# A change to a kernel

A Trainium2 kernel in Tile. Each change is traced through the code before it is run; then its result is given, and at the end why.

## The inputs

From the reference program:

~~~python
D_MODEL = 2048
BATCH = 1
SEQ = 256
DEPTH = 1
HEAD_DIM = 128
N_FOX = 6
N_SB = 6
N_MEM = 4
N_MEM_TOK = 256
D_FF = 5632
CONV_W = 3
BLOCK_Q = 128
N_BRANCH = 3
EPS = 1e-6
FOX_W = N_FOX * HEAD_DIM
SB_W = N_SB * HEAD_DIM
MEM_W = N_MEM * HEAD_DIM
IN_COLS = 3 * FOX_W + N_FOX + 3 * SB_W + MEM_W + N_BRANCH * D_MODEL
kernel_name = 'fox_stickbreak_memory_gated_hybrid'
_drawn_inputs = setup_inputs
def setup_inputs(seed: int = 0) -> dict:
    key = jax.random.key(seed)
    ks = jax.random.split(key, 24)
    f32 = jnp.float32
    nrm = lambda k, shape, fan_in: jax.random.normal(k, shape, f32) * (fan_in ** -0.5)
    gain = lambda k, shape: 1.0 + 0.05 * jax.random.normal(k, shape, f32)
    x = jax.random.normal(ks[0], (BATCH, SEQ, D_MODEL), f32)
    mem = jax.random.normal(ks[1], (BATCH, N_MEM_TOK, D_MODEL), f32)
    b_forget = (jnp.linspace(1.0, 6.0, N_FOX, dtype=f32)[None, :]
                + 0.1 * jax.random.normal(ks[4], (DEPTH, N_FOX), f32))
    return {
        'x': x,
        'mem': mem,
        'g_mix': gain(ks[2], (DEPTH, D_MODEL)),
        'w_in': nrm(ks[3], (DEPTH, D_MODEL, IN_COLS), D_MODEL),
        'b_forget': b_forget,
        'g_q_fox': gain(ks[5], (DEPTH, HEAD_DIM)),
        'g_k_fox': gain(ks[6], (DEPTH, HEAD_DIM)),
        'g_mem': gain(ks[7], (DEPTH, D_MODEL)),
        'w_mem_kv': nrm(ks[8], (DEPTH, D_MODEL, 2 * MEM_W), D_MODEL),
        'g_q_mem': gain(ks[9], (DEPTH, HEAD_DIM)),
        'g_k_mem': gain(ks[10], (DEPTH, HEAD_DIM)),
        'w_br_fox': nrm(ks[11], (DEPTH, FOX_W, D_MODEL), FOX_W),
        'w_br_sb': nrm(ks[12], (DEPTH, SB_W, D_MODEL), SB_W),
        'w_br_mem': nrm(ks[13], (DEPTH, MEM_W, D_MODEL), MEM_W),
        'b_gate': 0.01 * jax.random.normal(ks[14], (DEPTH, N_BRANCH, D_MODEL), f32),
        'w_out': nrm(ks[15], (DEPTH, D_MODEL, D_MODEL), D_MODEL),
        'g_ffn': gain(ks[16], (DEPTH, D_MODEL)),
        'w_up': nrm(ks[17], (DEPTH, D_MODEL, 2 * D_FF), D_MODEL),
        'conv_w': nrm(ks[18], (DEPTH, CONV_W, 2 * D_FF), CONV_W),
        'conv_b': 0.01 * jax.random.normal(ks[19], (DEPTH, 2 * D_FF), f32),
        'w_down': nrm(ks[20], (DEPTH, D_FF, D_MODEL), D_FF),
    }
def setup_inputs(seed=0):
    import zlib
    import numpy as np
    out = dict(_drawn_inputs(seed))
    spreads = {}
    factors = {'g_q_fox': 6.513,
     'g_k_fox': 7.273,
     'g_mem': 8.0,
     'g_q_mem': 8.0,
     'g_k_mem': 8.0,
     'b_gate': 8.0,
     'conv_b': 29.339,
     'g_ffn': 5.923}
    for name, (base, spread) in spreads.items():
        noise = np.random.default_rng([zlib.crc32(name.encode()), seed]).standard_normal(out[name].shape)
        drawn = base * np.exp(spread * noise) if base else spread * noise
        out[name] = __import__('jax').numpy.asarray(drawn.astype(out[name].dtype))
    for name, factor in factors.items():
        out[name] = (out[name] * factor).astype(out[name].dtype)
    return out
~~~

## The kernel

This version passes the check below.

~~~python
from collections import deque
from contextlib import ExitStack
import concourse.bass as bass
import concourse.tile as tile
from concourse import mybir
from concourse.masks import make_identity
from concourse._compat import with_exitstack
F32 = mybir.dt.float32
F32R = mybir.dt.float32r
AF = mybir.ActivationFunctionType
ALU = mybir.AluOpType
AX = mybir.AxisListType
P = 128
S = 256
NT = S // P
D = 2048
KT = D // P
HD = 128
N_FOX, N_SB, N_MEM = 6, 6, 4
FOX_W, SB_W, MEM_W = N_FOX * HD, N_SB * HD, N_MEM * HD
D_FF = 5632
FT = D_FF // P
EPS = 1e-6
SCALE = HD ** -0.5
NEG = -3.0e38
C_LOGIT = 3 * FOX_W
C_SB = C_LOGIT + N_FOX
C_MQ = C_SB + 3 * SB_W
C_GATE = C_MQ + MEM_W
PIECE = 1024
WBUFS = 4
SBUFS = 3
BLOCKS = 15
WINDOW = 2
@with_exitstack
def hybrid_block(
    ctx: ExitStack,
    tc: tile.TileContext,
    x: bass.AP,
    mem: bass.AP,
    g_mix: bass.AP,
    w_in: bass.AP,
    b_forget: bass.AP,
    g_q_fox: bass.AP,
    g_k_fox: bass.AP,
    g_mem: bass.AP,
    w_mem_kv: bass.AP,
    g_q_mem: bass.AP,
    g_k_mem: bass.AP,
    w_br_fox: bass.AP,
    w_br_sb: bass.AP,
    w_br_mem: bass.AP,
    b_gate: bass.AP,
    w_out: bass.AP,
    g_ffn: bass.AP,
    w_up: bass.AP,
    conv_w: bass.AP,
    conv_b: bass.AP,
    w_down: bass.AP,
    out: bass.AP,
):
    nc = tc.nc
    nc.scalar.preload_act_table_set("natural_log_exp_and_others")
    cst = ctx.enter_context(tc.tile_pool(name="cst", bufs=1))
    wp = ctx.enter_context(tc.tile_pool(name="wp", bufs=WBUFS))
    xt_pool = ctx.enter_context(tc.tile_pool(name="xt_pool", bufs=1))
    sm = ctx.enter_context(tc.tile_pool(name="sm", bufs=4))
    pp = ctx.enter_context(tc.tile_pool(name="pp", bufs=8, space=bass.MemoryType.PSUM))
    def bank(name):
        return pp.tile([P, 512], F32, tag="bank", name=name)
    waiting, active = deque(), []
    def later(gen):
        waiting.append(gen)
    def tick():
        while waiting and len(active) < WINDOW:
            active.append([waiting.popleft(), 0])
        for a in list(active):
            if a[1] > 0:
                a[1] -= 1
                continue
            try:
                a[1] = next(a[0]) or 0
            except StopIteration:
                active.remove(a)
    issued = set()
    def until(*names):
        while not issued.issuperset(names):
            yield
    def finish():
        while waiting or active:
            tick()
    def piece(src, a, n, name):
        raw = wp.tile([P, PIECE], F32, tag="raw", name=f"raw_{name}")
        hi = wp.tile([P, PIECE], F32R, tag="hi", bufs=SBUFS, name=f"hi_{name}")
        lo = wp.tile([P, PIECE], F32R, tag="lo", bufs=SBUFS, name=f"lo_{name}")
        m = a * n
        nc.sync.dma_start(raw[:, :m].rearrange("p (a n) -> p a n", a=a), src)
        nc.scalar.copy(hi[:, :m], raw[:, :m])
        nc.vector.tensor_tensor(lo[:, :m], raw[:, :m], hi[:, :m].bitcast(F32), ALU.subtract)
        return (
            hi[:, :m].rearrange("p (a n) -> p a n", a=a),
            lo[:, :m].rearrange("p (a n) -> p a n", a=a),
        )
    def product(x_of, w, nk, n0, n, name, before=None, first_step=2):
        ps = [bank(f"{name}_{t}") for t in range(NT)]
        wv = w.rearrange("(k p) n -> p k n", p=P)
        k = 0
        while k < nk:
            a = min(first_step if k < 2 else 2, nk - k)
            wh, wl = piece(wv[:, k : k + a, n0 : n0 + n], a, n, f"{name}_{k}")
            if before is not None:
                before(k)
            for j in range(a):
                first, last = k + j == 0, k + j == nk - 1
                xk = x_of(k + j)
                for t in range(NT):
                    xh = xk[:, t * P : (t + 1) * P]
                    xl = xk[:, S + t * P : S + (t + 1) * P]
                    o = ps[t][:, :n]
                    nc.tensor.matmul(o, lhsT=xh, rhs=wh[:, j, :], start=first, stop=False)
                    nc.tensor.matmul(o, lhsT=xl, rhs=wh[:, j, :], start=False, stop=False)
                    nc.tensor.matmul(o, lhsT=xh, rhs=wl[:, j, :], start=False, stop=last)
            tick()
            k += a
        return ps
    def split_to(dst, src, g=None):
        if g is None:
            nc.scalar.copy(dst[:, :S], src)
            nc.vector.tensor_tensor(dst[:, S:], src, dst[:, :S].bitcast(F32), ALU.subtract)
        else:
            nc.scalar.activation(dst[:, :S], src, AF.Copy, scale=g)
            nc.vector.scalar_tensor_tensor(
                dst[:, S:], src, g, dst[:, :S].bitcast(F32), ALU.mult, ALU.subtract
            )
    def transposed(dst, src, g, k, name):
        ps = bank(f"{name}_{k}")
        for j in range(2):
            for t in range(NT):
                nc.tensor.transpose(
                    ps[:, j * S + t * P : j * S + (t + 1) * P], src[:, t, (k + j) * P : (k + j + 1) * P], ident
                )
        for j in range(2):
            split_to(dst[:, k + j, :], ps[:, j * S : (j + 1) * S], g(k + j))
    ident = cst.tile([P, P], F32, name="ident")
    make_identity(nc, ident)
    xres = cst.tile([P, NT, D], F32, name="xres")
    xv = x[0].rearrange("(t p) d -> p t d", p=P)
    mv = mem[0].rearrange("(t p) d -> p t d", p=P)
    memres = xt_pool.tile([P, NT, D], F32, tag="xt", name="memres")
    def load_rows(q, srcs, name):
        n = sum(r for _, r in srcs)
        rows = cst.tile([n, P], F32, name=f"rows_{name}")
        at_row = 0
        for src, r in srcs:
            q.dma_start(rows[at_row : at_row + r, :], src)
            at_row += r
        return rows
    def to_columns(rows, dst, name):
        n = rows.shape[0]
        ps = bank(f"cols_{name}")
        nc.tensor.transpose(ps[:, :n], rows, ident[:n, :n])
        nc.vector.tensor_copy(dst, ps[:, :n])
    tiles_of = lambda g: g.rearrange("(k p) -> k p", p=P)
    def mem_piece(k):
        nc.sync.dma_start(memres[:, :, k * P : (k + 2) * P], mv[:, :, k * P : (k + 2) * P])
    rows_mem = load_rows(nc.scalar, [(tiles_of(g_mem[0]), KT)], "mem")
    mem_piece(0)
    rows_mix = load_rows(
        nc.scalar,
        [(tiles_of(g_mix[0]), KT), (tiles_of(g_ffn[0]), KT)] + [(g, 1) for g in (g_q_fox, g_k_fox, g_q_mem, g_k_mem)],
        "mix",
    )
    bfor = cst.tile([P, N_FOX], F32, name="bfor")
    nc.scalar.dma_start(bfor, b_forget[0].partition_broadcast(P))
    taps_rows = [load_rows(nc.scalar, [(tiles_of(r), 2 * FT)], f"taps{j}")
                 for j, r in enumerate((conv_w[0, 0], conv_w[0, 1], conv_w[0, 2], conv_b[0]))]
    ones = cst.tile([P, P], F32, name="ones")
    nc.gpsimd.memset(ones, 1.0)
    upto = cst.tile([P, P], F32, name="upto")
    nc.gpsimd.affine_select(
        upto, ones, pattern=[[1, P]], compare_op=ALU.is_ge, fill=0.0, base=0, channel_multiplier=-1
    )
    after = cst.tile([P, P], F32, name="after")
    nc.gpsimd.affine_select(
        after, ones, pattern=[[-1, P]], compare_op=ALU.is_gt, fill=0.0, base=0, channel_multiplier=1
    )
    qscale = cst.tile([P, 1], F32, name="qscale")
    nc.vector.memset(qscale, SCALE)
    gmem_c = cst.tile([P, KT], F32, name="gmem_c")
    to_columns(rows_mem, gmem_c, "mem")
    gmix_c = cst.tile([P, 2 * KT + 4], F32, name="gmix_c")
    gmem = lambda k: gmem_c[:, k : k + 1]
    gmix = lambda k: gmix_c[:, k : k + 1]
    gffn = lambda k: gmix_c[:, KT + k : KT + k + 1]
    gh = cst.tile([P, 4], F32, name="gh")
    taps = cst.tile([P, 4, 2 * FT], F32, name="taps")
    def constants():
        to_columns(rows_mix, gmix_c, "mix")
        for c, s in enumerate((SCALE, 1.0, SCALE, 1.0)):
            nc.vector.tensor_scalar_mul(gh[:, c : c + 1], gmix_c[:, 2 * KT + c : 2 * KT + c + 1], s)
        yield
        for j in range(4):
            to_columns(taps_rows[j], taps[:, j], f"taps{j}")
            yield
    def rsqrt_mean(dst, ss, n, count, name):
        a = sm.tile([P, 16], F32, tag="nwa", name=f"nwa_{name}")
        t = sm.tile([P, 16], F32, tag="nwt", name=f"nwt_{name}")
        y = sm.tile([P, 16], F32, tag="nwy", name=f"nwy_{name}")
        a, t, y = a[:, :n], t[:, :n], y[:, :n]
        nc.vector.tensor_scalar(a, ss, 1.0 / count, EPS, ALU.mult, ALU.add)
        nc.scalar.activation(t, a, AF.Ln)
        nc.scalar.activation(y, t, AF.Exp, scale=-0.5)
        nc.vector.tensor_tensor(t, y, y, ALU.mult)
        nc.vector.scalar_tensor_tensor(t, t, -0.5, a, ALU.mult, ALU.mult)
        nc.vector.scalar_tensor_tensor(dst, t, 1.5, y, ALU.add, ALU.mult)
    def square_part(ss, src, n, name):
        for t in range(NT):
            junk = sm.tile([P, 512], F32, tag="junk", bufs=2, name=f"junk_{name}_{t}_{n}")
            nc.scalar.activation(
                junk, src[:, t, n * 512 : (n + 1) * 512], AF.Square, accum_out=ss[:, t, n : n + 1]
            )
    def row_rstd(dst, ss, name):
        tot = sm.tile([P, NT], F32, tag="tot", name=f"tot_{name}")
        nc.vector.tensor_reduce(tot, ss, AX.X, ALU.add)
        rsqrt_mean(dst, tot, NT, D, name)
    rstd = cst.tile([P, NT], F32, name="rstd")
    rstd_m = cst.tile([P, NT], F32, name="rstd_m")
    rstd_f = cst.tile([P, NT], F32, name="rstd_f")
    ssm = cst.tile([P, NT, 4], F32, name="ssm")
    ssx = cst.tile([P, NT, 4], F32, name="ssx")
    ssf = cst.tile([P, NT, 4], F32, name="ssf")
    mix = ctx.enter_context(ExitStack())
    op = mix.enter_context(tc.tile_pool(name="op", bufs=1))
    bp = mix.enter_context(tc.tile_pool(name="bp", bufs=BLOCKS))
    gp = mix.enter_context(tc.tile_pool(name="gp", bufs=3))
    def block(name, dt=F32):
        return bp.tile([P, 1024], dt, tag="blk", name=name)
    def heads_of(b):
        return b.rearrange("p (h s) -> p h s", h=4)
    def rows_of(b):
        return b.rearrange("p (t n) -> p t n", t=NT)
    def plain_heads(ps, rs, name):
        y = rows_of(block(f"y_{name}"))
        for t in range(NT):
            nc.scalar.activation(y[:, t], ps[t], AF.Copy, scale=rs[:, t : t + 1])
        return y
    def norm_heads(ps, rs, name):
        y = plain_heads(ps, rs, name)
        ss = sm.tile([P, NT * 4], F32, tag="hss", name=f"hss_{name}")
        for t in range(NT):
            sq = sm.tile([P, 512], F32, tag="junk", bufs=2, name=f"sq_{name}_{t}")
            nc.scalar.activation(sq, y[:, t], AF.Square)
            nc.vector.tensor_reduce(
                ss[:, t * 4 : (t + 1) * 4], sq.rearrange("p (h d) -> p h d", h=4), AX.X, ALU.add
            )
        r = sm.tile([P, NT * 4], F32, tag="hr", name=f"hr_{name}")
        rsqrt_mean(r, ss, NT * 4, HD, name)
        for t in range(NT):
            yt = y[:, t].rearrange("p (h d) -> p h d", h=4)
            nc.vector.tensor_tensor(
                yt, yt, r[:, t * 4 : (t + 1) * 4].unsqueeze(2).to_broadcast([P, 4, HD]), ALU.mult
            )
        return y
    def heads_T(y, dst, gs, delay, name):
        yield delay
        for pr in range(2):
            ps = bank(f"hT_{name}_{pr}")
            for j in range(2):
                for t in range(NT):
                    h = 2 * pr + j
                    nc.tensor.transpose(
                        ps[:, j * S + t * P : j * S + (t + 1) * P], y[:, t, h * HD : (h + 1) * HD], ident
                    )
            out_v = dst[:, 2 * pr : 2 * pr + 2].rearrange("p h s -> p (h s)")
            if gs[pr] is None:
                nc.vector.tensor_copy(out_v, ps)
            else:
                nc.vector.tensor_scalar(out_v, ps, gs[pr], None, ALU.mult)
            if pr == 0:
                yield
        issued.add(name)
    memT = op.tile([P, KT, 2 * S], F32R, tag="ot", name="memT")
    transposed(memT, memres, gmem, 0, "mT")
    def next_mem(k):
        if k == 0:
            for kk in range(2, KT, 2):
                mem_piece(kk)
        if k % 2 == 0 and k + 2 < KT:
            transposed(memT, memres, gmem, k + 2, "mT")
    def mem_squares():
        for j in range(4):
            yield 1
            square_part(ssm, memres, j, "m")
        row_rstd(rstd_m, ssm, "m")
    later(mem_squares())
    ps = product(lambda k: memT[:, k], w_mem_kv[0], KT, 0, MEM_W, "mk", before=next_mem, first_step=1)
    for j in range(4):
        c = slice(j * 512, (j + 1) * 512)
        nc.sync.dma_start(xres[:, :, c], xv[:, :, c])
    finish()
    kmT = heads_of(block("kmT"))
    y = norm_heads(ps, rstd_m, "mk")
    xT = xt_pool.tile([P, KT, 2 * S], F32R, tag="xt", name="xT")
    def x_parts():
        for k in range(0, KT, 2):
            transposed(xT, xres, gmix, k, "xT")
            yield
        for j in range(4):
            square_part(ssx, xres, j, "x")
            yield
        row_rstd(rstd, ssx, "x")
    later(constants())
    later(heads_T(y, kmT, (gh[:, 3:4], gh[:, 3:4]), 2, "mk"))
    tick()
    later(x_parts())
    ps = product(lambda k: memT[:, k], w_mem_kv[0], KT, MEM_W, MEM_W, "mv")
    vm = rows_of(block("vm"))
    for t in range(NT):
        nc.scalar.activation(vm[:, t], ps[t], AF.Copy, scale=rstd_m[:, t : t + 1])
    proj = lambda n0, n, name: product(lambda k: xT[:, k], w_in[0], KT, n0, n, name)
    oT = op.tile([P, N_FOX + N_SB + N_MEM, 2 * S], F32R, tag="ot", name="oT")
    def softmax_rows(dst, src, name):
        nm = sm.tile([P, 1], F32, tag="nm", name=f"nm_{name}")
        nc.vector.tensor_reduce(nm, src, AX.X, ALU.max, negate=True)
        rs = sm.tile([P, 1], F32, tag="rs", name=f"rs_{name}")
        nc.scalar.activation(dst, src, AF.Exp, bias=nm, accum_out=rs)
        nc.vector.reciprocal(rs, rs)
        nc.vector.tensor_scalar(dst, dst, rs, None, ALU.mult)
    def weighted(pT, v, h, oh, o):
        c = slice((h % 4) * HD, (h % 4 + 1) * HD)
        vh = v[h // 4]
        nc.tensor.matmul(o[:, :S], lhsT=vh[:, 0, c], rhs=pT[:, :S], start=True, stop=False)
        nc.tensor.matmul(o[:, P:S], lhsT=vh[:, 1, c], rhs=pT[:, S : S + P], start=False, stop=True)
        split_to(oT[:, oh, :], o[:, :S])
    ps = proj(C_MQ, MEM_W, "mq")
    finish()
    qm = heads_of(block("qm"))
    y = norm_heads(ps, rstd, "mq")
    later(heads_T(y, qm, (gh[:, 2:3], gh[:, 2:3]), 2, "mq"))
    def mem_head(h):
        yield from until("mk", "mq")
        b = block(f"sm_{h}")
        s = b[:, : NT * S].rearrange("p (i s) -> p i s", i=NT)
        pT = b[:, NT * S :].rearrange("p (j s) -> p j s", j=NT)
        sp = bank(f"spm_{h}")
        for i in range(NT):
            nc.tensor.matmul(
                sp[:, i * S : (i + 1) * S], lhsT=qm[:, h, i * P : (i + 1) * P], rhs=kmT[:, h], start=True, stop=True
            )
        for i in range(NT):
            softmax_rows(s[:, i], sp[:, i * S : (i + 1) * S], f"m{h}_{i}")
        yield 2
        tp = bank(f"tpm_{h}")
        for i in range(NT):
            for j in range(NT):
                nc.tensor.transpose(tp[:, j * S + i * P : j * S + (i + 1) * P], s[:, i, j * P : (j + 1) * P], ident)
        nc.vector.tensor_copy(b[:, NT * S :], tp)
        yield
        for j in range(NT):
            nc.tensor.matmul(
                sp[:, :S], lhsT=vm[:, j, h * HD : (h + 1) * HD], rhs=pT[:, j], start=j == 0, stop=j == NT - 1
            )
        split_to(oT[:, N_FOX + N_SB + h, :], sp[:, :S])
    qk = [None] * 3
    vf = [None] * 2
    for c in range(3):
        ps = proj(c * 512, 512, f"f{c}")
        qk[c] = heads_of(block(f"qk_fox{c}"))
        y = norm_heads(ps, rstd, f"f{c}")
        gs = [gh[:, 0:1] if 4 * c + 2 * pr < N_FOX else gh[:, 1:2] for pr in range(2)]
        if c == 0:
            for h in range(N_MEM):
                later(mem_head(h))
        later(heads_T(y, qk[c], gs, 2, f"f{c}"))
    ps = proj(1536, 512, "f3")
    vf[0] = rows_of(block("vf0"))
    for t in range(NT):
        nc.scalar.activation(vf[0][:, t], ps[t], AF.Copy, scale=rstd[:, t : t + 1])
    ps = proj(2048, 262, "f4")
    vf[1] = rows_of(block("vf1"))
    fl = cst.tile([P, NT, N_FOX], F32, name="fl")
    for t in range(NT):
        nc.scalar.activation(vf[1][:, t, :256], ps[t][:, :256], AF.Copy, scale=rstd[:, t : t + 1])
        nc.vector.scalar_tensor_tensor(
            fl[:, t], ps[t][:, 256:262], rstd[:, t : t + 1], bfor, ALU.mult, ALU.add
        )
    lf = cst.tile([P, NT, N_FOX], F32, name="lf")
    ab = cst.tile([P, NT, N_FOX], F32, name="ab")
    cq = cst.tile([P, NT, N_FOX], F32, name="cq")
    nc.scalar.activation(ab, fl, AF.Abs)
    nc.scalar.activation(ab, ab, AF.Exp, scale=-1.0)
    nc.scalar.activation(ab, ab, AF.Ln, bias=1.0)
    nc.vector.scalar_tensor_tensor(lf, fl, 0.0, ab, ALU.min, ALU.subtract)
    def running_sums():
        yield 1
        cps = bank("cps")
        nc.tensor.matmul(cps[:, :N_FOX], lhsT=upto, rhs=lf[:, 0], start=True, stop=True)
        nc.tensor.matmul(cps[:, 8 : 8 + N_FOX], lhsT=ones, rhs=lf[:, 0], start=True, stop=False)
        nc.tensor.matmul(cps[:, 8 : 8 + N_FOX], lhsT=upto, rhs=lf[:, 1], start=False, stop=True)
        nc.vector.tensor_copy(cq[:, 0], cps[:, :N_FOX])
        nc.vector.tensor_copy(cq[:, 1], cps[:, 8 : 8 + N_FOX])
        issued.add("sums")
    def fox_head(h):
        yield from until("sums", "f0", "f1", "f2")
        q, k = qk[h // 4][:, h % 4], qk[(N_FOX + h) // 4][:, (N_FOX + h) % 4]
        b = block(f"fx_{h}")
        cb = b[:, :S].rearrange("p (j s) -> p j s", j=NT)
        ck = b[:, S : 2 * S]
        s = (b[:, 2 * S : 2 * S + P], b[:, 2 * S + P : 3 * S + P])
        pT = b[:, : 3 * P]
        nc.vector.tensor_copy(cb, cq[:, :, h : h + 1].to_broadcast([P, NT, P]))
        yield
        A = bank(f"fa_{h}")
        B = bank(f"fb_{h}")
        for j in range(NT):
            nc.tensor.matmul(A[:, j * P : (j + 1) * P], lhsT=cb[:, j], rhs=ident, start=True, stop=True)
        nc.tensor.matmul(B[:, :P], lhsT=q[:, :P], rhs=k[:, :P], start=True, stop=True)
        nc.tensor.matmul(A[:, S:], lhsT=q[:, P:], rhs=k, start=True, stop=True)
        nc.scalar.copy(ck, A[:, :S])
        for i, sp in enumerate((B[:, :P], A[:, S:])):
            nk = (i + 1) * P
            nc.vector.scalar_tensor_tensor(s[i], sp, cq[:, i, h : h + 1], ck[:, :nk], ALU.add, ALU.subtract)
            nc.gpsimd.affine_select(
                s[i][:, nk - P :], s[i][:, nk - P :], pattern=[[-1, P]], compare_op=ALU.is_ge,
                fill=NEG, base=0, channel_multiplier=1,
            )
            softmax_rows(s[i], s[i], f"f{h}_{i}")
        yield 2
        tp = B[:, P:]
        nc.tensor.transpose(tp[:, :P], s[0], ident)
        nc.tensor.transpose(tp[:, P : 2 * P], s[1][:, :P], ident)
        nc.tensor.transpose(tp[:, 2 * P :], s[1][:, P:], ident)
        nc.vector.tensor_copy(pT, tp)
        yield
        weighted(pT, vf, h, h, A)
    later(running_sums())
    for h in range(N_FOX):
        later(fox_head(h))
    qs = [None] * 3
    vs = [None] * 2
    for c in range(3):
        ps = proj(C_SB + c * 512, 512, f"s{c}")
        qs[c] = heads_of(block(f"qk_sb{c}"))
        y = plain_heads(ps, rstd, f"s{c}")
        gs = [qscale if 4 * c + 2 * pr < N_SB else None for pr in range(2)]
        later(heads_T(y, qs[c], gs, 0, f"s{c}"))
    ps = proj(C_SB + 1536, 512, "s3")
    vs[0] = rows_of(block("vs0"))
    for t in range(NT):
        nc.scalar.activation(vs[0][:, t], ps[t], AF.Copy, scale=rstd[:, t : t + 1])
    ps = proj(C_SB + 2048, 256, "s4")
    vs[1] = rows_of(block("vs1"))
    for t in range(NT):
        nc.scalar.activation(vs[1][:, t, :256], ps[t][:, :256], AF.Copy, scale=rstd[:, t : t + 1])
    W3 = 3 * P
    def diagonal(a):
        for c in (0, S):
            nc.gpsimd.affine_select(
                a[:, c : c + P], a[:, c : c + P], pattern=[[1, P]], compare_op=ALU.is_gt,
                fill=0.0, base=0, channel_multiplier=-1,
            )
    def sb_head(h):
        yield from until("s0", "s1", "s2")
        q, k = qs[h // 4][:, h % 4], qs[(N_SB + h) // 4][:, (N_SB + h) % 4]
        b = block(f"sb_{h}")
        lb, l1 = b[:, :W3], b[:, W3 : 2 * W3]
        Z = bank(f"z_{h}")
        z = Z[:, :W3]
        nc.tensor.matmul(z[:, :S], lhsT=k[:, :P], rhs=q, start=True, stop=True)
        nc.tensor.matmul(z[:, S:], lhsT=k[:, P:], rhs=q[:, P:], start=True, stop=True)
        nc.scalar.activation(lb, z, AF.Abs)
        nc.scalar.activation(lb, lb, AF.Exp, scale=-1.0)
        nc.scalar.activation(lb, lb, AF.Ln, bias=1.0)
        nc.vector.scalar_tensor_tensor(lb, z, 0.0, lb, ALU.min, ALU.subtract)
        nc.vector.tensor_tensor(l1, lb, z, ALU.subtract)
        diagonal(l1)
        yield 2
        r = bank(f"r_{h}")
        nc.tensor.matmul(r[:, :S], lhsT=after, rhs=l1[:, :S], start=True, stop=False)
        nc.tensor.matmul(r[:, P:S], lhsT=ones, rhs=l1[:, S:], start=False, stop=True)
        nc.tensor.matmul(r[:, S:W3], lhsT=after, rhs=l1[:, S:], start=True, stop=True)
        nc.vector.tensor_tensor(lb, lb, r[:, :W3], ALU.add)
        nc.scalar.activation(lb, lb, AF.Exp)
        diagonal(lb)
        yield 1
        weighted(lb, vs, h, N_FOX + h, Z)
    for h in range(N_SB):
        later(sb_head(h))
    mT = [None] * (KT // 2)
    branches = ((w_br_fox, 0, N_FOX, 0), (w_br_mem, N_FOX + N_SB, N_MEM, 2), (w_br_sb, N_FOX, N_SB, 1))
    def merged_T(acc, n):
        yield 1
        for pr in range(2):
            m = block(f"mT_{n}_{pr}", F32R).rearrange("p (j s) -> p j s", j=2)
            tp = bank(f"mt_{n}_{pr}")
            for j in range(2):
                for t in range(NT):
                    c = (2 * pr + j) * P
                    nc.tensor.transpose(tp[:, j * S + t * P : j * S + (t + 1) * P], acc[:, t, c : c + P], ident)
            for j in range(2):
                split_to(m[:, j], tp[:, j * S : (j + 1) * S])
            mT[2 * n + pr] = m
            yield
    for n in range(4):
        n0 = n * 512
        gate = []
        for b in range(3):
            bg = gp.tile([P, 512], F32, tag="bg", name=f"bg_{n}_{b}")
            nc.sync.dma_start(bg, b_gate[0, b, n0 : n0 + 512].partition_broadcast(P))
            ps = proj(C_GATE + b * D + n0, 512, f"g{n}_{b}")
            g = rows_of(block(f"g_{n}_{b}"))
            for t in range(NT):
                nc.vector.scalar_tensor_tensor(g[:, t], ps[t], rstd[:, t : t + 1], bg, ALU.mult, ALU.add)
            if n > 0:
                nc.scalar.activation(g, g, AF.Sigmoid)
            gate.append(g)
        if n == 0:
            finish()
            for g in gate:
                nc.scalar.activation(g, g, AF.Sigmoid)
        acc = rows_of(block(f"acc_{n}"))
        for i, (w, k0, nk, b) in enumerate(branches):
            ps = product(lambda k: oT[:, k0 + k], w[0], nk, n0, 512, f"b{n}_{b}")
            for t in range(NT):
                g = gate[b]
                if i == 0:
                    nc.vector.tensor_tensor(acc[:, t], g[:, t], ps[t], ALU.mult)
                else:
                    nc.vector.tensor_tensor(g[:, t], g[:, t], ps[t], ALU.mult)
                    nc.vector.tensor_tensor(acc[:, t], acc[:, t], g[:, t], ALU.add)
        later(merged_T(acc, n))
    hT = xt_pool.tile([P, KT, 2 * S], F32R, tag="xt", name="hT")
    rb = cst.tile([P, NT, P], F32, name="rb")
    rbc = cst.tile([P, S], F32, name="rbc")
    def hidden_T(n):
        yield
        transposed(hT, xres, gffn, 4 * n, "hT")
        transposed(hT, xres, gffn, 4 * n + 2, "hT")
        square_part(ssf, xres, n, "f")
        yield
        if n == 3:
            row_rstd(rstd_f, ssf, "f")
            nc.vector.tensor_copy(rb, rstd_f.unsqueeze(2).to_broadcast([P, NT, P]))
            yield 2
            rp = bank("rp")
            for t in range(NT):
                nc.tensor.matmul(rp[:, t * P : (t + 1) * P], lhsT=rb[:, t], rhs=ident, start=True, stop=True)
            nc.vector.tensor_copy(rbc, rp[:, :S])
    for n in range(4):
        c = slice(n * 512, (n + 1) * 512)
        ps = product(lambda k: mT[k // 2][:, k % 2], w_out[0], KT, n * 512, 512, f"o{n}")
        for t in range(NT):
            nc.vector.tensor_tensor(xres[:, t, c], xres[:, t, c], ps[t], ALU.add)
        later(hidden_T(n))
    mix.close()
    ff = ctx.enter_context(tc.tile_pool(name="ff", bufs=2))
    aT = ff.tile([P, FT, 2 * S], F32R, bufs=1, name="aT")
    upv = w_up[0].rearrange("(k p) n -> p k n", p=P)
    pads = []
    def padded():
        for i in range(2):
            u = ff.tile([P, S + 2], F32, bufs=1, name=f"u_{i}")
            nc.vector.memset(u[:, 0:2], 0.0)
            pads.append(u)
    ys = {}
    def conv(ps, f, s):
        if not pads:
            padded()
        ct = s * FT + f
        cr = ff.tile([P, S], F32, tag="cr", bufs=2, name=f"cr_{f}_{s}")
        nc.scalar.copy(cr, ps[:, S:])
        u = pads[f % 2]
        nc.vector.tensor_tensor(cr, cr, ps[:, :S], ALU.add)
        nc.vector.tensor_tensor(u[:, 2:], cr, rbc, ALU.mult)
        y = ff.tile([P, S], F32, tag="y", bufs=6, name=f"y_{f}_{s}")
        tap = lambda j: taps[:, j, ct : ct + 1]
        nc.scalar.activation(y, u[:, 2:], AF.Identity, scale=tap(2), bias=tap(3))
        nc.vector.scalar_tensor_tensor(y, u[:, 1 : S + 1], tap(1), y, ALU.mult, ALU.add)
        nc.vector.scalar_tensor_tensor(y, u[:, 0:S], tap(0), y, ALU.mult, ALU.add)
        if s == 0:
            nc.scalar.activation(y, y, AF.Silu)
            ys[f] = y
        else:
            g = ys.pop(f)
            nc.vector.tensor_tensor(g, g, y, ALU.mult)
            split_to(aT[:, f, :], g)
        return
        yield
    for f0 in range(0, FT, 4):
        for s in range(2):
            ps = [bank(f"u{f0 + i}_{s}") for i in range(4)]
            c0 = s * D_FF + f0 * P
            for k in range(0, KT, 2):
                hi, lo = piece(upv[:, k : k + 2, c0 : c0 + 512], 2, 512, f"u{f0}_{s}_{k}")
                for j in range(2):
                    first, last = k + j == 0, k + j == KT - 1
                    for i in range(4):
                        c = slice(i * P, (i + 1) * P)
                        nc.tensor.matmul(ps[i], lhsT=hi[:, j, c], rhs=hT[:, k + j, :], start=first, stop=False)
                        nc.tensor.matmul(
                            ps[i][:, :S], lhsT=lo[:, j, c], rhs=hT[:, k + j, :S], start=False, stop=last
                        )
                tick()
            for i in range(4):
                later(conv(ps[i], f0 + i, s))
    ov = out[0].rearrange("(t p) d -> p t d", p=P)
    for n in range(4):
        c = slice(n * 512, (n + 1) * 512)
        ps = product(lambda k: aT[:, k], w_down[0], FT, n * 512, 512, f"d{n}")
        for t in range(NT):
            o = sm.tile([P, 512], F32, tag="junk", bufs=2, name=f"o_{n}_{t}")
            nc.vector.tensor_tensor(o, xres[:, t, c], ps[t], ALU.add)
            nc.scalar.dma_start(ov[:, t, c], o)
_INS = [
    'x', 'mem', 'g_mix', 'w_in', 'b_forget', 'g_q_fox', 'g_k_fox', 'g_mem', 'w_mem_kv', 'g_q_mem', 'g_k_mem',
    'w_br_fox', 'w_br_sb', 'w_br_mem', 'b_gate', 'w_out', 'g_ffn', 'w_up', 'conv_w', 'conv_b', 'w_down',
]
_OUTS = [((1, 256, 2048), 'float32')]
def kernel(**inputs):
    import numpy as _np
    import concourse.bacc as _bacc
    import concourse.tile as _tile
    from concourse import mybir as _mybir
    from concourse.bass_utils import run_bass_kernel_spmd as _run
    nc = _bacc.Bacc("TRN2", target_bir_lowering=False, num_devices=1)
    arrays, args = {}, []
    for name in _INS:
        a = _np.ascontiguousarray(inputs[name])
        arrays[f"in_{name}_dram"] = a
        args.append(nc.dram_tensor(f"in_{name}_dram", a.shape, _mybir.dt.from_np(a.dtype), kind="ExternalInput").ap())
    for i, (shape, dtype) in enumerate(_OUTS):
        dt = _mybir.dt.from_np(_np.dtype(dtype))
        args.append(nc.dram_tensor(f"out_{i}_dram", shape, dt, kind="ExternalOutput").ap())
    with _tile.TileContext(nc) as tc:
        hybrid_block(tc, *args)
    r = _run(nc, [arrays], core_ids=[0])
    got = tuple(r.results[0][f"out_{i}_dram"] for i in range(len(_OUTS)))
    return got[0]
~~~

## The check

Each version is built for the chip and then run in the instruction-level simulator with its race detector on. The run must end, and the outputs must be finite and agree with the reference within bounds. A version can fail by a data race, a semaphore race, a deadlock, NaN or inf, wrong values, a read of memory that it has not written, or a refusal by the build. The simulator fills memory that was never written with NaN and refuses most reads of bytes that still belong to an earlier tile. Tile gives a tile its slot at its first write; tiles of one tag take their slots in the order in which the code first writes them, while other ready work may be reordered; a deadlock over slots is found when the kernel is built. The race detector takes semaphore waits and drains, with what follows from them, as order. Queue order serves between TensorE's matmuls and transposes, except in the row-tile case below; on another engine it does not order a compute instruction's write after an earlier compute instruction's read, whatever the distance. It also counts as data races, when nothing orders them, two engines on one PSUM bank and 32-partition quadrant, reads included; two matmuls from different row tiles of one tiling mode into one bank and quadrant; and two Pool instructions in which different Q7 cores both read or both write the same 16 partitions, the cores being counted from each operand's start partition. A wait on an engine's compute instruction covers its earlier compute instructions. Most reads of SBUF or PSUM bytes last written under another tensor's name are refused, padding included.

## Change 1, to the kernel above

~~~diff
--- before.py
+++ after.py
@@ -29,8 +29,9 @@
 C_GATE = C_MQ + MEM_W
 PIECE = 1024
 WBUFS = 4
-SBUFS = 3
-BLOCKS = 15
+SBUFS = 4
+PINNED = 10
+BLOCKS = 14
 WINDOW = 2
 @with_exitstack
 def hybrid_block(
@@ -89,14 +90,18 @@
     def finish():
         while waiting or active:
             tick()
+    pinned = [True]
+    def pin(ins):
+        if pinned[0]:
+            tc.keep_in_program_order(ins)
     def piece(src, a, n, name):
         raw = wp.tile([P, PIECE], F32, tag="raw", name=f"raw_{name}")
         hi = wp.tile([P, PIECE], F32R, tag="hi", bufs=SBUFS, name=f"hi_{name}")
         lo = wp.tile([P, PIECE], F32R, tag="lo", bufs=SBUFS, name=f"lo_{name}")
         m = a * n
         nc.sync.dma_start(raw[:, :m].rearrange("p (a n) -> p a n", a=a), src)
-        nc.scalar.copy(hi[:, :m], raw[:, :m])
-        nc.vector.tensor_tensor(lo[:, :m], raw[:, :m], hi[:, :m].bitcast(F32), ALU.subtract)
+        pin(nc.scalar.copy(hi[:, :m], raw[:, :m]))
+        pin(nc.vector.tensor_tensor(lo[:, :m], raw[:, :m], hi[:, :m].bitcast(F32), ALU.subtract))
         return (
             hi[:, :m].rearrange("p (a n) -> p a n", a=a),
             lo[:, :m].rearrange("p (a n) -> p a n", a=a),
@@ -110,16 +115,18 @@
             wh, wl = piece(wv[:, k : k + a, n0 : n0 + n], a, n, f"{name}_{k}")
             if before is not None:
                 before(k)
-            for j in range(a):
+            order = [(j, t) for j in range(a) for t in range(NT)]
+            if k + a == nk:
+                order.sort(key=lambda jt: jt[1])
+            for j, t in order:
                 first, last = k + j == 0, k + j == nk - 1
                 xk = x_of(k + j)
-                for t in range(NT):
-                    xh = xk[:, t * P : (t + 1) * P]
-                    xl = xk[:, S + t * P : S + (t + 1) * P]
-                    o = ps[t][:, :n]
-                    nc.tensor.matmul(o, lhsT=xh, rhs=wh[:, j, :], start=first, stop=False)
-                    nc.tensor.matmul(o, lhsT=xl, rhs=wh[:, j, :], start=False, stop=False)
-                    nc.tensor.matmul(o, lhsT=xh, rhs=wl[:, j, :], start=False, stop=last)
+                xh = xk[:, t * P : (t + 1) * P]
+                xl = xk[:, S + t * P : S + (t + 1) * P]
+                o = ps[t][:, :n]
+                nc.tensor.matmul(o, lhsT=xh, rhs=wh[:, j, :], start=first, stop=False)
+                nc.tensor.matmul(o, lhsT=xl, rhs=wh[:, j, :], start=False, stop=False)
+                nc.tensor.matmul(o, lhsT=xh, rhs=wl[:, j, :], start=False, stop=last)
             tick()
             k += a
         return ps
@@ -128,9 +135,11 @@
             nc.scalar.copy(dst[:, :S], src)
             nc.vector.tensor_tensor(dst[:, S:], src, dst[:, :S].bitcast(F32), ALU.subtract)
         else:
-            nc.scalar.activation(dst[:, :S], src, AF.Copy, scale=g)
-            nc.vector.scalar_tensor_tensor(
-                dst[:, S:], src, g, dst[:, :S].bitcast(F32), ALU.mult, ALU.subtract
+            pin(nc.scalar.activation(dst[:, :S], src, AF.Copy, scale=g))
+            pin(
+                nc.vector.scalar_tensor_tensor(
+                    dst[:, S:], src, g, dst[:, :S].bitcast(F32), ALU.mult, ALU.subtract
+                )
             )
     def transposed(dst, src, g, k, name):
         ps = bank(f"{name}_{k}")
@@ -159,21 +168,13 @@
         n = rows.shape[0]
         ps = bank(f"cols_{name}")
         nc.tensor.transpose(ps[:, :n], rows, ident[:n, :n])
-        nc.vector.tensor_copy(dst, ps[:, :n])
+        pin(nc.vector.tensor_copy(dst, ps[:, :n]))
     tiles_of = lambda g: g.rearrange("(k p) -> k p", p=P)
     def mem_piece(k):
         nc.sync.dma_start(memres[:, :, k * P : (k + 2) * P], mv[:, :, k * P : (k + 2) * P])
     rows_mem = load_rows(nc.scalar, [(tiles_of(g_mem[0]), KT)], "mem")
     mem_piece(0)
-    rows_mix = load_rows(
-        nc.scalar,
-        [(tiles_of(g_mix[0]), KT), (tiles_of(g_ffn[0]), KT)] + [(g, 1) for g in (g_q_fox, g_k_fox, g_q_mem, g_k_mem)],
-        "mix",
-    )
     bfor = cst.tile([P, N_FOX], F32, name="bfor")
-    nc.scalar.dma_start(bfor, b_forget[0].partition_broadcast(P))
-    taps_rows = [load_rows(nc.scalar, [(tiles_of(r), 2 * FT)], f"taps{j}")
-                 for j, r in enumerate((conv_w[0, 0], conv_w[0, 1], conv_w[0, 2], conv_b[0]))]
     ones = cst.tile([P, P], F32, name="ones")
     nc.gpsimd.memset(ones, 1.0)
     upto = cst.tile([P, P], F32, name="upto")
@@ -195,12 +196,24 @@
     gh = cst.tile([P, 4], F32, name="gh")
     taps = cst.tile([P, 4, 2 * FT], F32, name="taps")
     def constants():
+        yield 4
+        rows_mix = load_rows(
+            nc.sync,
+            [(tiles_of(g_mix[0]), KT), (tiles_of(g_ffn[0]), KT)]
+            + [(g, 1) for g in (g_q_fox, g_k_fox, g_q_mem, g_k_mem)],
+            "mix",
+        )
+        nc.sync.dma_start(bfor, b_forget[0].partition_broadcast(P))
+        taps_rows = block("taps_rows")[: 2 * FT, : 4 * P].rearrange("c (j p) -> c j p", p=P)
+        nc.sync.dma_start(taps_rows[:, :3], conv_w[0].rearrange("j (c p) -> c j p", p=P))
+        nc.sync.dma_start(taps_rows[:, 3], tiles_of(conv_b[0]))
+        yield 2
         to_columns(rows_mix, gmix_c, "mix")
         for c, s in enumerate((SCALE, 1.0, SCALE, 1.0)):
             nc.vector.tensor_scalar_mul(gh[:, c : c + 1], gmix_c[:, 2 * KT + c : 2 * KT + c + 1], s)
         yield
         for j in range(4):
-            to_columns(taps_rows[j], taps[:, j], f"taps{j}")
+            to_columns(taps_rows[:, j], taps[:, j], f"taps{j}")
             yield
     def rsqrt_mean(dst, ss, n, count, name):
         a = sm.tile([P, 16], F32, tag="nwa", name=f"nwa_{name}")
@@ -216,8 +229,10 @@
     def square_part(ss, src, n, name):
         for t in range(NT):
             junk = sm.tile([P, 512], F32, tag="junk", bufs=2, name=f"junk_{name}_{t}_{n}")
-            nc.scalar.activation(
-                junk, src[:, t, n * 512 : (n + 1) * 512], AF.Square, accum_out=ss[:, t, n : n + 1]
+            tc.keep_in_program_order(
+                nc.scalar.activation(
+                    junk, src[:, t, n * 512 : (n + 1) * 512], AF.Square, accum_out=ss[:, t, n : n + 1]
+                )
             )
     def row_rstd(dst, ss, name):
         tot = sm.tile([P, NT], F32, tag="tot", name=f"tot_{name}")
@@ -280,43 +295,69 @@
                 yield
         issued.add(name)
     memT = op.tile([P, KT, 2 * S], F32R, tag="ot", name="memT")
-    transposed(memT, memres, gmem, 0, "mT")
-    def next_mem(k):
-        if k == 0:
-            for kk in range(2, KT, 2):
-                mem_piece(kk)
-        if k % 2 == 0 and k + 2 < KT:
-            transposed(memT, memres, gmem, k + 2, "mT")
-    def mem_squares():
-        for j in range(4):
-            yield 1
-            square_part(ssm, memres, j, "m")
-        row_rstd(rstd_m, ssm, "m")
-    later(mem_squares())
-    ps = product(lambda k: memT[:, k], w_mem_kv[0], KT, 0, MEM_W, "mk", before=next_mem, first_step=1)
-    for j in range(4):
-        c = slice(j * 512, (j + 1) * 512)
-        nc.sync.dma_start(xres[:, :, c], xv[:, :, c])
-    finish()
-    kmT = heads_of(block("kmT"))
-    y = norm_heads(ps, rstd_m, "mk")
-    xT = xt_pool.tile([P, KT, 2 * S], F32R, tag="xt", name="xT")
-    def x_parts():
-        for k in range(0, KT, 2):
-            transposed(xT, xres, gmix, k, "xT")
-            yield
+    xT = None
+    def x_piece(k):
+        nc.sync.dma_start(xres[:, :, k * P : (k + 2) * P], xv[:, :, k * P : (k + 2) * P])
+    def x_squares():
         for j in range(4):
             square_part(ssx, xres, j, "x")
             yield
         row_rstd(rstd, ssx, "x")
-    later(constants())
-    later(heads_T(y, kmT, (gh[:, 3:4], gh[:, 3:4]), 2, "mk"))
-    tick()
-    later(x_parts())
-    ps = product(lambda k: memT[:, k], w_mem_kv[0], KT, MEM_W, MEM_W, "mv")
+    kv = [[bank(f"kv_{c}_{t}") for t in range(NT)] for c in range(2)]
+    kvw = w_mem_kv[0].rearrange("(k p) n -> p k n", p=P)
+    def kv_part(k, c, wh, wl):
+        for t in range(NT):
+            xh, xl = memT[:, k, t * P : (t + 1) * P], memT[:, k, S + t * P : S + (t + 1) * P]
+            o = kv[c][t]
+            nc.tensor.matmul(o, lhsT=xh, rhs=wh, start=k == 0, stop=False)
+            nc.tensor.matmul(o, lhsT=xl, rhs=wh, start=False, stop=False)
+            nc.tensor.matmul(o, lhsT=xh, rhs=wl, start=False, stop=k == KT - 1)
+    for k in range(KT):
+        if k == 0:
+            halves = []
+            for c in range(2):
+                halves.append(piece(kvw[:, :1, c * 512 : (c + 1) * 512], 1, 512, f"kv0_{c}"))
+                if c == 0:
+                    transposed(memT, memres, gmem, 0, "mT")
+                    mem_piece(2)
+        else:
+            wh, wl = piece(kvw[:, k : k + 1, :], 1, 1024, f"kv{k}")
+            halves = [(wh[:, :, c * 512 : (c + 1) * 512], wl[:, :, c * 512 : (c + 1) * 512]) for c in range(2)]
+        pinned[0] = k < PINNED
+        if k == 0:
+            kv_part(k, 0, halves[0][0][:, 0], halves[0][1][:, 0])
+        if k == 1:
+            for kk in (4, 6):
+                mem_piece(kk)
+        if 2 <= k < 6:
+            mem_piece(2 * k + 4)
+        if k == 3:
+            later(constants())
+        if 5 <= k < 9:
+            square_part(ssm, memres, k - 5, "m")
+        if k >= 6:
+            if k < 14:
+                x_piece(2 * (k - 6))
+        if k < 7:
+            transposed(memT, memres, gmem, 2 * k + 2, "mT")
+        if k == 9:
+            row_rstd(rstd_m, ssm, "m")
+            xT = xt_pool.tile([P, KT, 2 * S], F32R, tag="xt", name="xT")
+        if k >= 9:
+            transposed(xT, xres, gmix, 2 * (k - 9), "xT")
+        for c in range(1 if k == 0 else 0, 2):
+            kv_part(k, c, halves[c][0][:, 0], halves[c][1][:, 0])
+        tick()
+    transposed(xT, xres, gmix, 14, "xT")
+    while waiting or active:
+        tick()
+    kmT = heads_of(block("kmT"))
+    y = norm_heads(kv[0], rstd_m, "mk")
     vm = rows_of(block("vm"))
     for t in range(NT):
-        nc.scalar.activation(vm[:, t], ps[t], AF.Copy, scale=rstd_m[:, t : t + 1])
+        nc.scalar.activation(vm[:, t], kv[1][t], AF.Copy, scale=rstd_m[:, t : t + 1])
+    later(x_squares())
+    later(heads_T(y, kmT, (gh[:, 3:4], gh[:, 3:4]), 2, "mk"))
     proj = lambda n0, n, name: product(lambda k: xT[:, k], w_in[0], KT, n0, n, name)
     oT = op.tile([P, N_FOX + N_SB + N_MEM, 2 * S], F32R, tag="ot", name="oT")
     def softmax_rows(dst, src, name):
@@ -413,7 +454,7 @@
         A = bank(f"fa_{h}")
         B = bank(f"fb_{h}")
         for j in range(NT):
-            nc.tensor.matmul(A[:, j * P : (j + 1) * P], lhsT=cb[:, j], rhs=ident, start=True, stop=True)
+            nc.tensor.transpose(A[:, j * P : (j + 1) * P], cb[:, j], ident)
         nc.tensor.matmul(B[:, :P], lhsT=q[:, :P], rhs=k[:, :P], start=True, stop=True)
         nc.tensor.matmul(A[:, S:], lhsT=q[:, P:], rhs=k, start=True, stop=True)
         nc.scalar.copy(ck, A[:, :S])
@@ -544,7 +585,7 @@
             yield 2
             rp = bank("rp")
             for t in range(NT):
-                nc.tensor.matmul(rp[:, t * P : (t + 1) * P], lhsT=rb[:, t], rhs=ident, start=True, stop=True)
+                nc.tensor.transpose(rp[:, t * P : (t + 1) * P], rb[:, t], ident)
             nc.vector.tensor_copy(rbc, rp[:, :S])
     for n in range(4):
         c = slice(n * 512, (n + 1) * 512)
@@ -609,8 +650,12 @@
         ps = product(lambda k: aT[:, k], w_down[0], FT, n * 512, 512, f"d{n}")
         for t in range(NT):
             o = sm.tile([P, 512], F32, tag="junk", bufs=2, name=f"o_{n}_{t}")
-            nc.vector.tensor_tensor(o, xres[:, t, c], ps[t], ALU.add)
-            nc.scalar.dma_start(ov[:, t, c], o)
+            parts = 2 if n == 3 and t == NT - 1 else 1
+            for i in range(parts):
+                w = 512 // parts
+                oc, xc = slice(i * w, (i + 1) * w), slice(n * 512 + i * w, n * 512 + (i + 1) * w)
+                nc.vector.tensor_tensor(o[:, oc], xres[:, t, xc], ps[t][:, oc], ALU.add)
+                nc.scalar.dma_start(ov[:, t, xc], o[:, oc])
 _INS = [
     'x', 'mem', 'g_mix', 'w_in', 'b_forget', 'g_q_fox', 'g_k_fox', 'g_mem', 'w_mem_kv', 'g_q_mem', 'g_k_mem',
     'w_br_fox', 'w_br_sb', 'w_br_mem', 'b_gate', 'w_out', 'g_ffn', 'w_up', 'conv_w', 'conv_b', 'w_down',
~~~

### Trace

1. Hunks in order.
 - Constants: `SBUFS` 3→4 (tags hi, lo), `PINNED = 10`, `BLOCKS` 15→14 (tag blk).
 - `pin` wraps the ACT and DVE instructions of `piece`, `split_to` (with g) and `to_columns`.
 - `product`: in the last chunk the (j, t) pairs are sorted by t.
 - `rows_mix`, `bfor` and the taps loads leave the prologue for the generator `constants()`, on `nc.sync`. The taps rows go into one blk slot.
 - `square_part` is always kept in program order.
 - The two memory products become one k loop over four kv banks. memT and xT transposes, `x_piece`, squares and `constants()` are placed by k.
 - `fox_head` and `hidden_T`: two matmuls against `ident` become transposes.
 - Output: the last tile is added and stored in two halves.

2. `product`, last chunk a=2, nk=16, k=14: order (0,0),(1,0),(0,1),(1,1). For t=0, stop falls at k+j=15, the last write to that bank. start is true only where k+j=0, and nk is at least 4, so the first chunk is not the last one. Each bank still sees its k values ascending. Closed.

3. Memory pieces. `mem_piece(0)` is in the prologue, 2 at k=0, 4 and 6 at k=1, then `2 * k + 4` for k=2..5 gives 8, 10, 12, 14. memT: 0 is transposed at k=0 before `kv_part(0, 0)`; `2 * k + 2` for k=0..6 gives 2..14. Chunk 2 serves k=2 and 3 and is made at k=0; chunk 14 is made at k=6 and used at k=14. The piece read at k=0 (chunk 2) was issued in the same trip, before the read. At k=6 chunk 14 was issued at k=5. All memT reads have an earlier writer.

4. Squares: `square_part(ssm, memres, k - 5, "m")` for k=5..8 reads columns of 512. j=3 at k=8 reads chunks 12 and 14, loaded at k=4 and 5. `row_rstd(rstd_m, ...)` at k=9 has all four columns of ssm. Closed.

5. Slot of tag xt (bufs=1): xT is first written at k=9, when memres must be free. Its last readers are the transposes at k=6 and the squares at k=8, all earlier in program order. Does a pinned instruction ahead of those wait for xT? The pinned copies up to k=8 need only memT and raw pieces. No cycle.

6. PSUM: kv holds four of eight banks. `transposed` and `to_columns` take one bank at a time from the other four, each evacuated by its own reads. Bank groups: kv[c][t] starts with `start=k == 0` and nothing else touches that bank. Four free banks are enough for one-bank users. Closed.

7. xres: `x_piece(2 * (k - 6))` for k=6..13 loads 0..14. `transposed(xT, xres, gmix, 2 * (k - 9), "xT")` for k=9..15 reads 0..12, then 14 after the loop. Each chunk was issued three trips before. Closed for xres.

8. The same call reads a second operand, the scale `gmix(k + j)`, which is `gmix_c[:, k : k + 1]`. Who writes gmix_c? Only `to_columns(rows_mix, gmix_c, "mix")` inside `constants()`. Is that resumed before k=9? `later(constants())` stands under `if k == 3:`. Each trip calls `tick()` once, at its end.
 - Tick of k=3: the generator enters active with count 0, `next` runs to `yield 4`, count 4.
 - Ticks k=4, 5, 6, 7: the branch `if a[1] > 0` takes the count to 3, 2, 1, 0 and continues.
 - Tick k=8: `next` runs the DMAs of rows_mix, bfor and taps, stops at `yield 2`, count 2.
 - Ticks k=9, 10: count 1, 0.
 - Tick k=11: `next` runs `to_columns(rows_mix, gmix_c, "mix")`, the first write of gmix_c.

9. Could another tick bring it forward? Before and inside this loop no `product` is called, so no extra tick runs; `finish()` is no longer called before the loop, and `while waiting or active` comes after it. So the write is traced at the end of trip 11.

10. The reads: trip k=9 traces `transposed(xT, xres, gmix, 0, "xT")`, whose `split_to` issues `nc.scalar.activation(dst[:, :S], src, AF.Copy, scale=g)` with g = gmix_c[:, 0:1], then the DVE op with the same scalar. Trips 10 and 11 do so for columns 2 to 5, k=11 being before its tick. Tile takes dependencies from the order in which code is traced: a read traced ahead of the write gets a write-after-read edge, so the later write is held behind the reads, not the reverse. The column gains 0..5 are read before any byte of gmix_c is written. From k=12 the reads follow the write.

11. Could the first read be harmless? gmix_c is a cst tile with no memset, and nothing else under its name writes it. Its slot would be given only at a first write. So the read finds unwritten bytes, on every schedule. If it were let through, the fill is NaN and xT would carry it into every projection; the read itself is met first.

12. Remaining places. taps_rows: 88 partitions, four rows of 128 floats in a 1024-float block; `[:, :3]` and `[:, 3]` are both written before `to_columns`. Legal, as `ident[:n, :n]` is 88 wide. bfor is written at k=8 and read in f4. Fine.

13. Space, bytes per partition in the later phase (mix closed). cst about 23680; wp 12 x 4096 = 49152; xt 32768; sm about 5504; ff 90112 + 2112 + 2048 + 6144 = 100416. Sum 211520 against about 212,800 (about 208 KiB in the Trainium skill's SBUF page). The earlier phase has 32768 + 57344 + 6144 = 96256 in place of ff, so is smaller. It fits, by about 1.3 KiB.

14. Transposes in `fox_head` and `hidden_T`: `cb[:, j]` and `rb[:, t]` are [128, 128] fp32 with fp32 ident and give the same out as in.T @ ident. In A the later matmul writes columns from S on; nothing accumulates onto the transposed columns before ck is read. Closed.

15. Output halves: n=3, t=1, w=256: both slices of o are added and then stored from the same bytes; `xc` runs 1536..1792 and 1792..2048. Closed.

16. Weighing: one certain fault stands, the scale gmix_c read at trips 9 to 11 ahead of its only write at trip 11. It holds on any schedule, because the trace order sets the dependency. A refusal in the build over an unwritten tile, or NaN in an output, are other ways the same fault might be named. The forecast is a read of memory never written.

Verdict before the run: it reads memory that it has not written, or goes out of bounds (chance of passing: 3 in 100).

### Result

The version read memory that it had not written, or went out of bounds.

~~~text
RuntimeError: Attempt to read data for sbuf tensor gmix_c_94 (id: 16) accessed memory that's uninitialized
~~~

## Trying a fix

Steps 8 to 11 found this fault: gmix_c_94 is `gmix_c`, read by `transposed` from k=9, written by `constants()` only in tick 11. The start at `if k == 3:` is three trips late; starting at k=0 puts the write in tick 8 with both delays kept.

~~~diff
--- before.py
+++ after.py
@@ -332,5 +332,5 @@
         if 2 <= k < 6:
             mem_piece(2 * k + 4)
-        if k == 3:
+        if k == 0:
             later(constants())
         if 5 <= k < 9:
~~~

Tick 0 reaches `yield 4`, tick 5 issues the loads, tick 8 writes `gmix_c`, and trip 9 reads it. The taps columns follow in ticks 9 to 12. No tile is added, and one-bank users still have four PSUM banks beside kv. The `gmix_c` copy now falls under `pin`, since 8 is below `PINNED`, but its inputs come earlier in program order. A fault in later, unrun code could have been hidden by the first; the recounted block peak stays below 14. Chance of passing: 88 in 100.

The patched version passed the check.

The pass confirms that queuing `constants()` at k=0 puts the write of `gmix_c` ahead of its first read; the patched version was not run on a chip. The patch cures the fault. It gives up some lateness: the constant loads are issued in tick 5, ahead of every `x_piece`, instead of tick 8. Shortening `yield 4` to `yield 1` would also mend it. No hunk was tested alone.

## Why change 1 failed

The deciding rule is the one in step 10: dependencies follow traced order, so a later write cannot feed an earlier read. In the kernel before the change, `later(constants())` and a `tick()` preceded `later(x_parts())`, so the write was traced first.

On a chip. The fault would do harm there too: leftover SBUF bytes would scale six of the sixteen column blocks of xT (not run).

The trace in hindsight. Steps 8 to 11 decided it, and they hold: the count of ticks puts the write at the end of trip 11 and the first read in trip 9. The memory chunks of step 3 and the three-trip lead of the x pieces in step 7 hold as well. Step 5 names too few inputs: the pinned copies that fill memT read a PSUM bank holding transposed `memres` and the scale `gmem_c`, neither of which waits for xT, so its conclusion stands. The pass of the patched version, which differs from the failing one in one line, bears out for the simulator only what steps 5, 6, 13 and 14 concluded about the xt slot, the banks, the space and the transposes.

To carry over. When a load or constant setup moves into a generator that is resumed by counted ticks, count the ticks to its first write and compare that trip with the first trip that reads the tile, scale operands included.
